# A change to a kernel

A Trainium2 kernel in Tile. Each change is traced through the code before it is run; then its result is given, and at the end why.

## The inputs

From the reference program:

~~~python
D_MODEL = 1024
BATCH = 1
SEQ = 512
DEPTH = 2
N_EVEN = (DEPTH + 1) // 2
N_ODD = DEPTH // 2
EPS = 1e-6
NEG = -1e30
TINY = 1e-30
Q_BLOCK = 128
D_FF = 2816
NUM_BUCKETS = 32
MAX_DISTANCE = 2048
N_BIAS_COLS = 16
MLA_HEADS = 8
MLA_Q_RANK = 256
MLA_KV_RANK = 128
MLA_NOPE = 64
MLA_ROPE = 32
MLA_V = 64
MLA_QK_DIM = MLA_NOPE + MLA_ROPE
ROPE_THETA = 10000.0
DIL_PATTERNS = ((128, 1), (512, 4), (2048, 16))
DIL_HEADS_PER_GROUP = 4
DIL_HEADS = DIL_HEADS_PER_GROUP * len(DIL_PATTERNS)
DIL_HEAD_DIM = 64
DIL_BIAS_COL0 = 0
SWA_HEADS = 8
SWA_KV_HEADS = 2
SWA_HEAD_DIM = 64
SWA_WINDOW = 128
SWA_BIAS_COL0 = 0
NSA_HEADS = 8
NSA_KV_HEADS = 2
NSA_HEAD_DIM = 64
NSA_CMP_LEN = 32
NSA_CMP_STRIDE = 16
NSA_CMP_HIDDEN = 128
NSA_SLC_BLOCK = 64
NSA_TOP_N = 16
NSA_WINDOW = 512
NSA_FORCE = 1e6
NSA_BIAS_COL0 = 8
AB_MLA_COLS = MLA_Q_RANK + MLA_KV_RANK + MLA_ROPE
AB_DIL_COLS = 3 * DIL_HEADS * DIL_HEAD_DIM
AB_IN = AB_MLA_COLS + AB_DIL_COLS
CD_IN = CD_SWA_COLS + CD_NSA_COLS
~~~

The reference program's inputs, by name, type and shape:

~~~text
x: float32 [1, 512, 1024]
rel_bias: float32 [32, 16]
ffn1_norm: float32 [2, 1024]
ffn1_w_gate: float32 [2, 1024, 2816]
ffn1_w_up: float32 [2, 1024, 2816]
ffn1_w_down: float32 [2, 2816, 1024]
mix_norm: float32 [2, 1024]
ffn2_norm: float32 [2, 1024]
ffn2_w_gate: float32 [2, 1024, 2816]
ffn2_w_up: float32 [2, 1024, 2816]
ffn2_w_down: float32 [2, 2816, 1024]
ab_w_in: float32 [1, 1024, 2720]
mla_q_a_norm: float32 [1, 256]
mla_w_q_b: float32 [1, 256, 768]
mla_kv_a_norm: float32 [1, 128]
mla_w_kv_b: float32 [1, 128, 1024]
mla_q_norm: float32 [1, 96]
mla_k_norm: float32 [1, 96]
dil_q_norm: float32 [1, 64]
dil_k_norm: float32 [1, 64]
ab_w_out: float32 [1, 768, 1024]
cd_w_in: float32 [1, 1024, 2072]
swa_q_norm: float32 [1, 64]
swa_k_norm: float32 [1, 64]
swa_sinks: float32 [1, 8]
nsa_q_norm: float32 [1, 64]
nsa_k_norm: float32 [1, 3, 64]
nsa_cmp_pos: float32 [1, 2, 32, 64]
nsa_cmp_w1: float32 [1, 2, 2048, 128]
nsa_cmp_w2: float32 [1, 2, 128, 64]
cd_w_out: float32 [1, 1024, 1024]
~~~

## The kernel

This version passes the check below. Parts that the changes do not touch are left out, as marked.

~~~python
import math
from contextlib import ExitStack
import numpy as np
import concourse.bass as bass
import concourse.tile as tile
from concourse import mybir
F32 = mybir.dt.float32
F32R = mybir.dt.float32r
AF = mybir.ActivationFunctionType
OP = mybir.AluOpType
AX = mybir.AxisListType
T = 512
D = 1024
KT = D // 128
# ... lines 15 to 17 left out
EPS = 1e-6
CONSTS = ("perm", "imask", "cs", "rgain", "lgain", "dgain", "mgain", "sgain", "ngain", "sinks", "cpos", "cw2", "cbig", "cok")
# ... lines 20 to 22 left out
FAMS = {"F0": (256, (0, 4), 1, lambda d: (d >= 0) & (d <= 128)),
        "F1": (128, (4, 8), 4, lambda d: d >= 0),
        "F2": (128, (8, 12), 4, lambda d: (d >= 0) & (d % 4 == 0)),
# ... lines 26 to 33 stand in the diff
        self.tc, self.nc, self.A = tc, tc.nc, A
        self.pu = ctx.enter_context(tc.tile_pool(name="pu", bufs=1))
        self.pw = ctx.enter_context(tc.tile_pool(name="pw", bufs=1))
        self.pc = ctx.enter_context(tc.tile_pool(name="pc", bufs=1))
        self.sm = ctx.enter_context(tc.tile_pool(name="sm", bufs=1))
        self.pd = ctx.enter_context(tc.tile_pool(name="pd", bufs=1, space=bass.MemoryType.DRAM))
        self.pp = ctx.enter_context(tc.tile_pool(name="pp", bufs=1, space=bass.MemoryType.PSUM))
        nc, c = self.nc, self.pc
# ... lines 42 to 47 left out
        self.mhalf = c.tile([128, 1], F32, name="mhalf")
        nc.gpsimd.memset(self.mhalf, -0.5)
    def consts(self):
        nc, c, A = self.nc, self.pc, self.A
# ... lines 52 to 63 left out
    def u(self, tag, name, dt=F32):
        return self.pu.tile([128, 512], dt, name=name, tag=tag, bufs=UNITS[tag])
    def ps(self, tag, name, dt=F32):
        return self.pp.tile([128, 512], dt, name=name, tag=tag, bufs=BANKS[tag])
    def small(self, shape, name, bufs=2):
        return self.sm.tile(shape, F32, name=name, tag=name, bufs=bufs)
    def mid(self, shape, name):
        return self.sm.tile(shape, F32, name=name, tag="mid", bufs=4)
    def load(self, src):
        a, b = src.shape[1:]
        raw = self.pw.tile([128, a * b], F32, name="raw", tag="raw", bufs=3)
        self.nc.sync.dma_start(raw, src.rearrange("p a b -> p (a b)"))
        return raw
    def weight(self, src):
        nc = self.nc
        a, b = src.shape[1:]
        raw = self.load(src)
        hi = self.pw.tile([128, a * b], F32R, name="whi", tag="whi", bufs=2)
        lo = self.pw.tile([128, a * b], F32R, name="wlo", tag="wlo", bufs=2)
# ... lines 83 to 92 left out
    def mm3(self, p, terms):
        for n, (w, x) in enumerate(terms):
            self.nc.tensor.matmul(p, lhsT=w, rhs=x, start=n == 0, stop=n == len(terms) - 1)
    def split(self, src, hi, lo, scale=None):
        nc = self.nc
        if scale is None:
            nc.scalar.copy(hi, src)
            nc.vector.tensor_tensor(lo, src, hi.bitcast(F32), OP.subtract)
        else:
            nc.scalar.activation(hi, src, AF.Copy, scale=scale)
            nc.vector.scalar_tensor_tensor(lo, src, scale, hi.bitcast(F32), OP.mult, OP.subtract)
    def norm_tile(self, j, d):
        nc = self.nc
        x = self.x[d]
        hi, lo = self.u("xm", "xh", F32R), self.u("xm", "xl", F32R)
        self.split(x, hi, lo, self.gn[:, j, d:d + 1])
        self.xg.append((hi, lo))
        if d == 0:
            self.sq = self.u("z", "sqa")
            nc.gpsimd.tensor_tensor(self.sq, x, x, OP.mult)
        else:
            t = self.u("z", "sqt")
            nc.gpsimd.tensor_tensor(t, x, x, OP.mult)
            nc.gpsimd.tensor_tensor(self.sq, self.sq, t, OP.add)
# ... lines 117 to 129 left out
    def norm_bcast(self):
# ... lines 131 to 135 left out
        p = self.ps("t", "prb")
        nc.tensor.matmul(p, lhsT=self.ones, rhs=dg, start=True, stop=True)
        rb = self.u("z", "rb")
        nc.scalar.copy(rb, p)
        return rb
    def ffn(self, li, nj, out=None, setup=False):
        nc = self.nc
# ... lines 143 to 149 stand in the diff
                w = self.weights(gu[f], 4)
                pg, pu = self.ps("s", "pg"), self.ps("t", "pu")
                for p, o in ((pg, 0), (pu, 128)):
                    self.mm3(p, [(w[k][x][:, o:o + 128], xg[k][y]) for k in range(KT) for x, y in TERMS])
                if rb is None:
# ... lines 155 to 161 left out
                ah, al = self.u(atags[n], "ah", F32R), self.u(atags[n + 1], "al", F32R)
                self.split(tu, ah, al)
                a.append((ah, al))
            if setup and not half:
                self.consts()
# ... lines 167 to 173 stand in the diff
                    if nj is not None:
                        self.norm_tile(nj, d)
                    if out is not None:
                        nc.sync.dma_start(out[:, d, :], self.x[d])
    def load_x(self):
        nc = self.nc
        self.x, self.xg = [], []
        for d in range(KT):
# ... lines 182 to 186 left out
    def bias_build(self):
# ... lines 188 to 190 left out
        self.bias = {}
        for name, (c, cols, dist, ok) in FAMS.items():
# ... lines 193 to 197 left out
            for lo in range(0, m, 400):
                hi = min(lo + 400, m)
                w = hi - lo
                oh, mk, v = self.u("z", "oh"), self.u("z", "mk"), self.u("z", "bv")
# ... lines 202 to 206 left out
                nc.sync.dma_start(dr[:, :, lo:hi], v[:n, None, :w].to_broadcast([n, 128, w]))
    def bias_load(self, name, h0, n, dst):
        dr = self.bias[name]
        c = FAMS[name][0]
        m = c + 127
        src = bass.AP(tensor=dr.tensor, offset=dr.offset + h0 * 128 * m + 127,
                      ap=[[m - 1, 128], [128 * m, n], [1, c]])
        self.nc.sync.dma_start(dst.rearrange("p (h c) -> p h c", c=c), src)
# ... lines 215 to 221 stand in the diff
            w = self.weight(src[:, ks[0]:ks[-1] + 1])
            for i in range(4):
                for k in ks:
                    for a, b in TERMS:
                        self.nc.tensor.matmul(ps[i][:, :n], lhsT=sel(self.xg[k][b], i), rhs=w[a][:, k - k0],
# ... lines 227 to 250 stand in the diff
        nc.scalar.activation(s, s, AF.Exp, bias=st, scale=-1.0, accum_out=ss)
    def qk(self, d, q, terms, start, cols):
        for n, (a, b) in enumerate(terms):
            self.nc.tensor.matmul(d, lhsT=a[:, q * 128:(q + 1) * 128], rhs=b[:, cols[0]:cols[1]],
                                  start=start and n == 0, stop=n == len(terms) - 1, skip_group_check=True)
    def full_scores(self, terms, bias):
        st, ss = self.small([128, 4], "st", 4), self.small([128, 4], "ss", 4)
        b0, b1, b2 = (self.ps("s", "s%d" % n) for n in range(3))
# ... lines 259 to 266 stand in the diff
        return e, ss
# ... lines 268 to 304 stand in the diff
        half = lambda x, i: x[i // 2][:, (i % 2) * 256:(i % 2) * 256 + 256]
        e = [half(us, i) for i in range(4)]
        for i in range(4):
            k0 = max(i - 1, 0) * 128
            self.qk(half(banks, i), i, terms, i % 2 == 0, (k0, k0 + 256))
            if i % 2:
                for j in (i - 1, i):
                    d = half(banks, j)
                    if j == 0:
                        self.scores(d[:, 0:128], e[0][:, 128:256], bias[:, 128:256], st[0], ss[0], init)
                    else:
# ... lines 316 to 346 stand in the diff
        res = lambda x, i: x.rearrange("p (s a) -> p a s", a=4)[:, i, :]
        rn, rr = self.norm_scale(), self.norm_scale(res)
        zm = [self.u("z", "zm") for _ in range(4)]
        zr = self.small([128, 4, 32], "zr", 1)
        zqk = [[self.u("z", "zqk") for _ in range(4)] for _ in range(3)]
        zv = [[self.u("z", "zv") for _ in range(2)] for _ in range(3)]
        def put(dst, lo, w, i, p, r=rn):
            nc.scalar.activation(dst, p[:, lo:lo + w], AF.Copy, scale=r[:, i:i + 1])
# ... lines 355 to 367 left out
        def emit_qk(g, half):
            def em(i, p):
                put(zqk[g][i][:, half * 256:half * 256 + 256], 0, 256, i, p, rr)
            return em
        def emit_v(g):
            def em(i, p):
                put(zv[g][i // 2][:, (i % 2) * 256:(i % 2) * 256 + 256], 0, 256, i, p, rr)
            return em
# ... lines 376 to 421 stand in the diff
                nc.tensor.matmul(p[:, :32], lhsT=self.perm[:, 0, a], rhs=spm[:, a].rearrange("p i n -> p (i n)"),
                                 start=a == 0, stop=a == 3)
            nc.vector.tensor_copy(al[:, :, :, 1:3, :].rearrange("p i t g e -> p i t (g e)"),
                                  p[:, :32].rearrange("p (i t n) -> p i t n", i=4, t=2))
            mm = self.small([128, 4, 2], "mm")
            nc.vector.tensor_reduce(mm, al[:, :, 0].rearrange("p i g e -> p i e g"), AX.X, OP.min)
            dd = self.small([128, 4, 3, 2], "dd")
            nc.vector.tensor_tensor(dd, mm[:, :, None, :].to_broadcast([128, 4, 3, 2]), al[:, :, 0], OP.subtract)
# ... lines 430 to 434 left out
            nc.vector.tensor_tensor(dd, dd, mm[:, :, None, :].to_broadcast([128, 4, 3, 2]), OP.mult)
            p = self.ps("t", "pst")
            for a in range(4):
                nc.tensor.matmul(p[:, a * 16:a * 16 + 16], lhsT=self.perm[:, 1, a],
                                 rhs=dd[:, :, 1:3, :].rearrange("p i g e -> p i (g e)"),
                                 start=a == 0, stop=a == 3, skip_group_check=True)
            wm = self.mid([128, 4, 4, 4], "wm")
            nc.vector.tensor_tensor(wm, p[:, :64].rearrange("p (a i n) -> p a i n", a=4, i=4),
# ... lines 443 to 489 stand in the diff
        nat = lambda x, i: x[:, i * 128:(i + 1) * 128]
        ss = self.small([128, 3, 4], "lss", 1)
        for i in range(4):
            for n, v in enumerate((zm[i][:, 0:256], zm[i][:, 256:384], zr[:, i])):
                t = self.u("t", "sq")
                nc.vector.scalar_tensor_tensor(t[:, :v.shape[1]], v, 1.0, v, OP.mult, OP.mult,
                                               accum_out=ss[:, n, i:i + 1])
# ... lines 497 to 499 left out
        ssr = self.small([128, 4], "lssr", 1)
# ... lines 501 to 512 left out
        for n in range(2):
            for s in range(2):
                nc.vector.tensor_tensor(tab[:, n, s], self.cs[:, s],
                                        self.rgain[:, n, s, None, :].to_broadcast([128, 4, 32]), OP.mult)
        kr = self.small([128, 4, 32], "kr", 1)
        kt = self.mid([128, 4, 32], "krt")
        nc.vector.tensor_tensor(kr, zr, tab[:, 1, 0], OP.mult)
        nc.vector.tensor_tensor(kt[:, :, 0:16], zr[:, :, 16:32], tab[:, 1, 1, :, 0:16], OP.mult)
        nc.vector.tensor_tensor(kt[:, :, 16:32], zr[:, :, 0:16], tab[:, 1, 1, :, 16:32], OP.mult)
        nc.vector.tensor_tensor(kr, kr, kt, OP.add)
# ... lines 523 to 567 stand in the diff
                    h = 2 * pr + e
# ... lines 569 to 585 stand in the diff
        r = self.norm_scale()
        nat = lambda x, i: x[:, i * 128:(i + 1) * 128]
        two = lambda x, i: x[i // 2][:, (i % 2) * 256:(i % 2) * 256 + 256]
        zc = [self.u("z", "zc") for _ in range(4)]
        znq = [self.u("z", "znq") for _ in range(4)]
        znk = [self.u("z", "znk") for _ in range(2)]
        znv = [self.u("z", "znv") for _ in range(2)]
# ... lines 593 to 611 left out
        nc.scalar.activation(gate, gate, AF.Exp, scale=-1.0)
        nc.vector.tensor_scalar(gate, gate, 1.0, None, OP.add)
        nc.vector.reciprocal(gate, gate)
        gates = gate.rearrange("p i (h b) -> p i h b", b=3)
        kch, kcl, vbd = self.compress(zc)
# ... lines 617 to 623 stand in the diff
        for t in range(2):
            fu = [self.u("z", "fu") for _ in range(2)]
            fv = [f[:, :496].rearrange("p (m g c) -> p m g c", m=8, g=2) for f in fu]
            for g in range(2):
                p = self.ps("t", "pct")
# ... lines 629 to 631 left out
                for l in range(2):
                    es = slice(64 * l, 64 * l + 64)
# ... lines 634 to 660 left out
        jk, ss = self.mid([64, 64], "kcj"), self.small([64, 1], "kcs", 1)
        nc.vector.tensor_copy(kc[:, 0], p[:64, :64])
        nc.vector.scalar_tensor_tensor(jk, kc[:, 0], 1.0, kc[:, 0], OP.mult, OP.mult, accum_out=ss)
        nc.vector.tensor_scalar(ss, ss, 1.0 / 64, EPS, OP.mult, OP.add)
        nc.gpsimd.tensor_tensor(ss, ss, self.mhalf[:64], OP.pow)
        nc.vector.tensor_scalar(kc[:, 1], kc[:, 0], ss, None, OP.mult)
        nc.vector.tensor_copy(kc[:, 0], kc[:, 1])
        p = self.ps("t", "pkt")
        nc.tensor.transpose(p[:, :64], kc.rearrange("p a e -> p (a e)"), self.ident[:64, :64])
# ... lines 670 to 678 stand in the diff
            nc.vector.tensor_copy(y, gl[1][:, g, None, :].to_broadcast([128, 4, 32]))
            p = self.ps("t", "pvc")
            nc.tensor.matmul(p[:, :64], lhsT=y.rearrange("p a c -> p (a c)"), rhs=self.cw2[:, 1], start=True,
                             stop=True)
# ... lines 683 to 696 stand in the diff
    def stack_t(self, st, h):
        p = self.ps("t", "pqt", F32R)
        self.transposes(p, [((128, i * 128), st[i][:, h * 128:(h + 1) * 128]) for i in range(4)])
        q = self.u("qk", "qst", F32R)
        self.nc.scalar.copy(q, p.bitcast(F32))
        return q
    def key_t(self, kd, n, gain):
        p = self.ps("t", "pkt")
        self.transposes(p, [((128, i * 128), kd[i][:, n * 128:(n + 1) * 128]) for i in range(4)])
# ... lines 706 to 737 stand in the diff
                for h in range(4):
                    o = i * 128 + h * 32
                    for n, k in enumerate((kch, kcl)):
                        nc.tensor.matmul(p[:, o:o + 32], lhsT=qs[h][:, i * 128:(i + 1) * 128],
                                         rhs=k[:, g * 32:g * 32 + 32], start=i == 0 and h == 0 and n == 0,
                                         stop=n == 1, skip_group_check=True)
            e = self.u("e", "ec")
            ev = e.rearrange("p (i h c) -> p i h c", i=4, h=4)
            pv = p.rearrange("p (i h c) -> p i h c", i=4, h=4)
# ... lines 747 to 751 left out
            nc.vector.tensor_tensor(ev, ev, m[:, :, :, None].to_broadcast([128, 4, 4, 32]), OP.subtract)
            nc.scalar.activation(e, e, AF.Exp, scale=-1.0)
            for i in range(4):
                nc.vector.tensor_tensor(ev[:, i], ev[:, i], self.cok[:, i, None, :].to_broadcast([128, 4, 32]),
                                        OP.mult)
            nc.vector.tensor_reduce(m, ev, AX.X, OP.add)
            nc.vector.tensor_scalar(m, m, 1e-30, None, OP.max)
# ... lines 759 to 768 stand in the diff
                    self.bias_load("F4", 4 * g + h, 1, nb)
                    for b in range(2):
                        ex, sm = self.full_scores([(qs[h], ks[b][0]), (qs[h], ks[b][1])], nb)
# ... lines 772 to 797 stand in the diff
                self.bias_load("F3", 4 * g + 2 * j, 2, nb)
                for f in range(2):
                    h = 4 * g + 2 * j + f
                    q = self.stack_t(st, 2 * j + f)
                    s = self.small([128, 3, 4], "ws", 4)
                    col = lambda n: [s[:, n, i:i + 1] for i in range(4)]
                    ex = self.band_scores([(q, k[0]), (q, k[1])], nb[:, f * 256:f * 256 + 256], col(0), col(1),
                                          self.sinks[:, 1, h:h + 1])
                    nc.scalar.activation(s[:, 2], s[:, 0], AF.Exp, bias=self.sinks[:, 0, h:h + 1], scale=1.0)
                    nc.vector.tensor_tensor(s[:, 1], s[:, 1], s[:, 2], OP.add)
# ... lines 808 to 818 stand in the diff
    u = up.reshape(KT, 128, NF, 128).transpose(2, 1, 0, 3)
    d = down.reshape(2, HF, 128, KT, 128).transpose(0, 3, 2, 1, 4)
    return np.concatenate([g, u], -1), d
def pack(i):
    A = {}
    A["xT"] = i["x"][0].T.reshape(KT, 128, T).transpose(1, 0, 2)
# ... lines 825 to 836 left out
    oh, mk = [], []
    for c, _, dist, ok in FAMS.values():
# ... lines 839 to 865 left out
    A["qb"] = i["mla_w_q_b"][0].reshape(2, 128, 2, 384).transpose(2, 1, 0, 3)
    kv = i["mla_w_kv_b"][0].reshape(128, 2, 4, 2, 64).transpose(1, 0, 3, 2, 4)
    A["kvb"] = kv.reshape(2, 128, 1, 512)
    A["lgain"] = np.concatenate([i["mla_q_a_norm"][0], i["mla_kv_a_norm"][0]]).reshape(3, 128).T
    qg, kg = i["mla_q_norm"][0], i["mla_k_norm"][0]
    one = np.ones(32, f32)
    A["mgain"] = np.stack([np.concatenate([qg[:64], one]), np.concatenate([kg[:64], one])], 1)
# ... lines 873 to 879 stand in the diff
    for n, t in enumerate(([kc, vc], [nq[:, :256]], [nq[:, 256:]], [ks, kw], [vs, vw, ng], [sq[:, :256]],
                           [sq[:, 256:]], [sk, sv])):
        t = np.concatenate(t, 1)
        A["cd%d" % n] = t.reshape(KT, 128, t.shape[1]).transpose(1, 0, 2)
# ... lines 884 to 886 left out
    A["cpos"] = i["nsa_cmp_pos"][0].reshape(2, 16, 128).transpose(2, 0, 1)
    A["cw1"] = i["nsa_cmp_w1"][0].reshape(2, 16, 128, 128).transpose(0, 2, 1, 3)
    A["cw2"] = i["nsa_cmp_w2"][0].transpose(1, 0, 2)
    tok = np.arange(4)[None, :, None] * 128 + p[:, None, None]
    c = np.arange(32)[None, None, :]
# ... lines 892 to 898 stand in the diff
        t = Trunk(ctx, tc, A)
# ... lines 900 to 911 left out
    A = {k[3:]: nc.dram_tensor(k, v.shape, mybir.dt.from_np(v.dtype), kind="ExternalInput").ap()
         for k, v in arrays.items()}
# ... lines 914 to 919 left out
~~~

## The check

Each version is built for the chip and then run in the instruction-level simulator with its race detector on. The run must end, and the outputs must be finite and agree with the reference within bounds. A version can fail by a data race, a semaphore race, a deadlock, NaN or inf, wrong values, a read of memory that it has not written, or a refusal by the build. The simulator fills memory that was never written with NaN and refuses most reads of bytes that still belong to an earlier tile. Tile gives a tile its slot at its first write; tiles of one tag take their slots in the order in which the code first writes them, while other ready work may be reordered; a deadlock over slots is found when the kernel is built. The race detector takes semaphore waits and drains, with what follows from them, as order. Queue order serves between TensorE's matmuls and transposes, except in the row-tile case below; on another engine it does not order a compute instruction's write after an earlier compute instruction's read, whatever the distance. It also counts as data races, when nothing orders them, two engines on one PSUM bank and 32-partition quadrant, reads included; two matmuls from different row tiles of one tiling mode into one bank and quadrant; and two Pool instructions in which different Q7 cores both read or both write the same 16 partitions, the cores being counted from each operand's start partition. A wait on an engine's compute instruction covers its earlier compute instructions. Most reads of SBUF or PSUM bytes last written under another tensor's name are refused, padding included.

## Change 1, to the kernel above

~~~diff
--- before.py
+++ after.py
@@ -26,8 +26,8 @@
         "F3": (256, (0, 8), 1, lambda d: (d >= 0) & (d < 128)),
         "F4": (512, (8, 16), 1, lambda d: d >= 0)}
 FOFF = dict(zip(FAMS, np.cumsum([0] + [f[0] + 127 for f in FAMS.values()]).tolist()))
-UNITS = {"x": 8, "xm": 16, "z": 26, "o": 8, "qk": 8, "e": 8, "t": 8}
-BANKS = {"s": 3, "t": 3, "o": 2}
+UNITS = {"x": 8, "xm": 16, "z": 26, "o": 8, "qk": 6, "e": 9, "t": 6}
+BANKS = {"s": 3, "t": 2, "o": 1, "z": 2}
 TERMS = ((0, 0), (1, 0), (0, 1))
 class Trunk:
     def __init__(self, ctx, tc, A):
@@ -143,7 +143,7 @@
         gu, dn = self.A["gu"][li], self.A["dn"][li]
         xg, rb = self.xg, None
         self.xg = []
-        atags = ["o"] * 8 + ["qk"] * 8 + ["e"] * 6
+        atags = ["o"] * 8 + ["e"] * 9 + ["qk"] * 5
         for half in range(2):
             a = []
             for f in range(half * HF, (half + 1) * HF):
@@ -167,7 +167,7 @@
                 self.bias_build()
             for d in range(KT):
                 w = self.weights(dn[half, d], 6)
-                p = self.ps("o", "py")
+                p = self.ps("z", "py")
                 self.mm3(p, [(w[f][i], a[f][j]) for f in range(HF) for i, j in TERMS])
                 nc.vector.scalar_tensor_tensor(self.x[d], p, 0.5, self.x[d], OP.mult, OP.add)
                 if half:
@@ -215,7 +215,7 @@
     def proj(self, src, sel, emit):
         n = src.shape[2]
         self.turn = not getattr(self, "turn", False)
-        ps = [self.ps(t, "pz") for t in ("ttto" if self.turn else "ssso")]
+        ps = [self.ps(t, "pz") for t in ("zztt" if self.turn else "ssso")]
         per = 1024 // n
         for k0 in range(0, KT, per):
             ks = range(k0, min(k0 + per, KT))
@@ -227,24 +227,41 @@
                                               start=k == 0 and a == b, stop=k == KT - 1 and b == 1)
                 if ks[-1] == KT - 1:
                     emit(i, ps[i][:, :n])
-    def head_norm(self, z, dst=None):
-        nc = self.nc
-        h, w = z.shape[1:]
-        t = self.u("t", "sq")
-        tv = t[:, :h * w].rearrange("p (a b) -> p a b", a=h)
-        nc.scalar.activation(tv, z, AF.Square)
-        r = self.small([128, 8], "hr", 4)[:, :h]
-        nc.vector.tensor_reduce(r, tv, AX.X, OP.add)
+    def head_norm(self, zs, dst=None):
+        nc = self.nc
+        h, w = zs[0].shape[1:]
+        r = self.small([128, 4, 8], "hr", 3)[:, :, :h]
+        for i, z in enumerate(zs):
+            t = self.u("t", "sq")
+            tv = t[:, :h * w].rearrange("p (a b) -> p a b", a=h)
+            if i % 2:
+                nc.scalar.activation(tv, z, AF.Square)
+            else:
+                nc.gpsimd.tensor_tensor(tv, z, z, OP.mult)
+            nc.vector.tensor_reduce(r[:, i], tv, AX.X, OP.add)
         self.rsq(r, r, w)
-        if dst is None:
-            nc.vector.tensor_tensor(z, z, r[:, :, None].to_broadcast([128, h, w]), OP.mult)
-        else:
-            nc.vector.tensor_tensor(dst, z[:, :, None, :].to_broadcast([128, h, 2, w]),
-                                    r[:, :, None, None].to_broadcast([128, h, 2, w]), OP.mult)
+        for i, z in enumerate(zs):
+            if dst is None:
+                nc.vector.tensor_tensor(z, z, r[:, i, :, None].to_broadcast([128, h, w]), OP.mult)
+            else:
+                nc.vector.tensor_tensor(dst[i], z[:, :, None, :].to_broadcast([128, h, 2, w]),
+                                        r[:, i, :, None, None].to_broadcast([128, h, 2, w]), OP.mult)
     def transposes(self, p, blocks):
         for o, s in blocks:
             self.nc.tensor.transpose(p[:o[0], o[1]:o[1] + 128], s,
                                      self.identr if s.dtype == F32R else self.ident)
+    def copy(self, dst, src, scale=None):
+        nc = self.nc
+        self.flip = not getattr(self, "flip", False)
+        if self.flip:
+            if scale is None:
+                nc.scalar.copy(dst, src)
+            else:
+                nc.scalar.activation(dst, src, AF.Copy, scale=scale)
+        elif scale is None:
+            nc.vector.tensor_copy(dst, src)
+        else:
+            nc.vector.tensor_scalar(dst, src, scale, None, OP.mult)
     def scores(self, sp, s, nbias, st, ss, init=3e38):
         nc = self.nc
         nc.vector.tensor_tensor_reduce(s, sp, nbias, 1.0, init, OP.add, OP.min, st)
@@ -259,8 +276,10 @@
         dst = [b0[:, 0:256], b0[:, 256:512], b1[:, :384], b2]
         u0, u1, u2 = (self.u("e", "e%d" % n) for n in range(3))
         e = [u0[:, 0:128], u0[:, 256:512], u1[:, :384], u2]
+        least = 256 if terms[0][0].dtype == F32R else 0
         for i in (3, 2, 0, 1):
-            self.qk(dst[i], i, terms, i != 1, (0, max(256, 128 * (i + 1))))
+            w = max(least, 128 * (i + 1))
+            self.qk(dst[i][:, :w], i, terms, i != 1, (0, w))
             for j in ((), (0, 1), (2,), (3,))[i]:
                 w = 128 * (j + 1)
                 self.scores(dst[j][:, :w], e[j], bias[:, 512 - w:], st[:, j:j + 1], ss[:, j:j + 1])
@@ -268,37 +287,33 @@
     def scale_rows(self, e, w):
         self.nc.gpsimd.tensor_scalar(e, e, w, 1.0, OP.mult, OP.mult)
     def pt(self, blocks):
-        nc = self.nc
         p = self.ps("t", "pt")
-        self.transposes(p, [((128, o), v) for o, v in blocks])
-        lo, hi = blocks[0][0], blocks[-1][0] + 128
-        h, l = self.u("t", "th", F32R), self.u("t", "tl", F32R)
-        if lo:
-            nc.gpsimd.memset(h[:, :lo].bitcast(F32), 0.0)
-            nc.gpsimd.memset(l[:, :lo].bitcast(F32), 0.0)
-        self.split(p[:, lo:hi], h[:, lo:hi], l[:, lo:hi])
-        return h, l
-    def pv(self, o, terms, first, last):
-        terms = [(v[x], t[y][:, f:g], q) for v, t, (f, g), q in terms for x, y in TERMS]
-        for n, (v, m, q) in enumerate(terms):
-            self.nc.tensor.matmul(o[:, q:q + m.shape[1]], lhsT=v, rhs=m, start=first and n == 0,
-                                  stop=last and n == len(terms) - 1, skip_group_check=True)
+        self.transposes(p, [((128, n * 128), v) for n, v in enumerate(blocks)])
+        t = self.u("t", "th")
+        n = len(blocks) * 128
+        self.copy(t[:, :n], p[:, :n])
+        return t
+    def pv(self, o, v, t, start, stop):
+        self.nc.tensor.matmul(o, lhsT=v, rhs=t, start=start, stop=stop, skip_group_check=True)
     def full_pv(self, o, v, e, rs, first, last):
         for i in range(4):
             self.scale_rows(e[i], rs[:, i:i + 1])
         blk = lambda j, i: e[i][:, j * 128:(j + 1) * 128]
-        a = self.pt([(128 * i, blk(0, i)) for i in range(4)])
-        self.pv(o, [(v[0], a, (0, 512), 0)], first, False)
-        b = self.pt([(128 * i - 128, blk(1, i)) for i in range(1, 4)])
-        self.pv(o, [(v[1], b, (0, 384), 128)], False, False)
-        c = self.pt([(128, blk(3, 3)), (256, blk(2, 2)), (384, blk(2, 3))])
-        self.pv(o, [(v[2], c, (256, 512), 256), (v[3], c, (0, 256), 256)], False, last)
-    def band_pv(self, o, v, e, first, last):
+        a = self.pt([blk(0, i) for i in range(4)])
+        self.pv(o, v[0], a, first, False)
+        b = self.pt([blk(1, i) for i in range(1, 4)])
+        self.pv(o[:, 128:], v[1], b[:, 0:384], False, False)
+        c = self.pt([blk(2, 2), blk(2, 3), blk(3, 3)])
+        self.pv(o[:, 256:], v[2], c[:, 0:256], False, False)
+        self.pv(o[:, 384:], v[3], c[:, 256:384], False, last)
+    def band_pv(self, o, v, e, last):
         blk = lambda j, i: e[i][:, 128:256] if i == j else e[i][:, 0:128]
-        a = self.pt([(0, blk(0, 0)), (128, blk(0, 1)), (256, blk(1, 1)), (384, blk(1, 2))])
-        self.pv(o, [(v[0], a, (0, 256), 0), (v[1], a, (256, 512), 128)], first, False)
-        b = self.pt([(128, blk(3, 3)), (256, blk(2, 2)), (384, blk(2, 3))])
-        self.pv(o, [(v[2], b, (256, 512), 256), (v[3], b, (0, 256), 256)], False, last)
+        a = self.pt([blk(0, 0), blk(0, 1), blk(1, 1), blk(1, 2)])
+        self.pv(o[:, 0:256], v[0], a[:, 0:256], True, False)
+        self.pv(o[:, 128:384], v[1], a[:, 256:512], False, False)
+        b = self.pt([blk(2, 2), blk(2, 3), blk(3, 3)])
+        self.pv(o[:, 256:512], v[2], b[:, 0:256], False, False)
+        self.pv(o[:, 384:512], v[3], b[:, 256:384], False, last)
     def band_scores(self, terms, bias, st, ss, init=3e38):
         banks = [self.ps("s", "s0"), self.ps("s", "s1")]
         us = [self.u("e", "e0"), self.u("e", "e1")]
@@ -316,31 +331,35 @@
                         self.scores(d, e[j], bias, st[j], ss[j], init)
         return e
     def tile_scores(self, terms, bias, st, ss):
-        banks = [self.ps("s", "s0"), self.ps("s", "s1")]
-        u = self.u("e", "e0")
+        nc = self.nc
+        p, u = self.ps("s", "s0"), self.u("e", "e0")
         e = [u[:, i * 128:(i + 1) * 128] for i in range(4)]
         for i in range(4):
-            k0 = min(i, 2) * 128
-            self.qk(banks[i // 2][:, (i % 2) * 256:(i % 2) * 256 + 256], i, terms, i % 2 == 0, (k0, k0 + 256))
-            if i % 2:
-                for j in (i - 1, i):
-                    f = (j % 2) * 256 + (128 if j == 3 else 0)
-                    self.scores(banks[j // 2][:, f:f + 128], e[j], bias, st[j], ss[j])
+            self.qk(p[:, i * 128:(i + 1) * 128], i, terms, i == 0, (i * 128, (i + 1) * 128))
+        for i in range(4):
+            nc.vector.tensor_tensor_reduce(e[i], p[:, i * 128:(i + 1) * 128], bias, 1.0, 3e38, OP.add, OP.min,
+                                           st[:, i:i + 1])
+        mx = self.small([128, 4], "mx")
+        nc.vector.tensor_scalar(mx, st, -1.0, None, OP.mult)
+        uv = u.rearrange("p (i k) -> p i k", i=4)
+        nc.gpsimd.tensor_tensor(uv, uv, mx[:, :, None].to_broadcast([128, 4, 128]), OP.add)
+        nc.scalar.activation(u, u, AF.Exp, scale=-1.0)
+        nc.vector.tensor_reduce(ss, uv, AX.X, OP.add)
         return e
-    def out_proj(self, src, feats, nj):
+    def out_proj(self, src, feats, nj, tag="o"):
         self.xg = []
         nf = len(feats)
-        fs = []
-        for f in feats:
-            h, l = self.u("qk", "oh", F32R), self.u("e", "ol", F32R)
-            self.split(f, h, l)
-            fs.append((h, l))
         for d in range(KT):
             w = self.weights(src[d], nf)
-            p = self.ps("o", "py")
-            self.mm3(p, [(w[f][a], fs[f][b]) for f in range(nf) for a, b in TERMS])
+            p = self.ps("z", "py")
+            self.mm3(p, [(w[f][a], feats[f][b]) for f in range(nf) for a, b in TERMS])
             self.nc.vector.tensor_tensor(self.x[d], p, self.x[d], OP.add)
-            self.norm_tile(nj, d)
+            if nj is not None:
+                self.norm_tile(nj, d)
+    def feature(self, o, tag):
+        h, l = self.u(tag, "oh", F32R), self.u(tag, "ol", F32R)
+        self.split(o, h, l)
+        return h, l
     def mix0(self, nj):
         nc, A = self.nc, self.A
         nat = lambda x, i: x[:, i * 128:(i + 1) * 128]
@@ -376,46 +395,43 @@
         for g in (1, 2):
             for n, em in enumerate((emit_qk(g, 0), emit_qk(g, 1), emit_v(g))):
                 self.proj(A["abp%d" % (3 * g - 3 + n)], res, em)
-        fd = self.dilated(zqk, zv)
-        fm = self.latent(zm, zr)
-        self.out_proj(A["abo"], fm + fd, nj)
+        f = self.dilated(zqk, zv) + self.latent(zm, zr)
+        self.out_proj(A["abo0"], f[:4], None)
+        self.out_proj(A["abo1"], f[4:], nj)
     def dilated(self, zqk, zv):
         nc = self.nc
         feats = []
+        mk = self.imask
         for g in range(3):
-            for i in range(4):
-                self.head_norm(zqk[g][i].rearrange("p (h e) -> p h e", h=8))
-        mk = self.imask
+            self.head_norm([z.rearrange("p (h e) -> p h e", h=8) for z in zqk[g]])
         for pr in range(2):
             b0, b1 = self.u("z", "b0"), self.u("z", "b1")
             self.bias_load("F0", 2 * pr, 2, b0)
             self.bias_load("F1", 2 * pr, 2, b1[:, 0:256])
             self.bias_load("F2", 2 * pr, 2, b1[:, 256:512])
             al = self.small([128, 4, 2, 3, 2], "al")
-            sp = self.small([128, 4, 8], "sp")
+            sp = self.small([128, 8, 4], "sp")
             ex = {}
             for g in range(3):
                 pq, pk = self.ps("t", "pqt"), self.ps("t", "pkt")
                 self.transposes(pq, [((128, i * 128), zqk[g][i][:, pr * 128:pr * 128 + 128]) for i in range(4)])
                 self.transposes(pk, [((128, i * 128), zqk[g][i][:, 256 + pr * 128:384 + pr * 128])
                                      for i in range(4)])
-                qh, ql, kh, kl = (self.u("qk", n, F32R) for n in ("qth", "qtl", "kth", "ktl"))
-                self.split(pq, qh, ql)
-                self.split(pk, kh, kl, self.dgain[:, 0:1])
+                q, k = self.u("qk", "qt"), self.u("qk", "kt")
+                self.copy(q, pq)
+                self.copy(k, pk, self.dgain[:, 0:1])
                 for e in range(2):
                     es = slice(64 * e, 64 * e + 64)
-                    terms = [(qh[es], kh[es]), (qh[es], kl[es]), (ql[es], kh[es])]
                     if g == 0:
-                        ex[g, e] = self.band_scores(terms, b0[:, e * 256:e * 256 + 256],
+                        ex[g, e] = self.band_scores([(q[es], k[es])], b0[:, e * 256:e * 256 + 256],
                                                     [al[:, i, 0, 0, e:e + 1] for i in range(4)],
                                                     [al[:, i, 1, 0, e:e + 1] for i in range(4)])
                     else:
                         n = 2 * (g - 1) + e
-                        ex[g, e] = self.tile_scores(terms, b1[:, n * 128:n * 128 + 128],
-                                                    [sp[:, i, n:n + 1] for i in range(4)],
-                                                    [sp[:, i, 4 + n:5 + n] for i in range(4)])
+                        ex[g, e] = self.tile_scores([(q[es], k[es])], b1[:, n * 128:n * 128 + 128], sp[:, n],
+                                                    sp[:, 4 + n])
             spm = self.mid([128, 4, 4, 8], "spm")
-            nc.vector.tensor_tensor(spm, sp[:, :, None, :].to_broadcast([128, 4, 4, 8]),
+            nc.vector.tensor_tensor(spm, sp.rearrange("p n a -> p a n")[:, :, None, :].to_broadcast([128, 4, 4, 8]),
                                     mk[:, None, :, None].to_broadcast([128, 4, 4, 8]), OP.mult)
             p = self.ps("t", "pst")
             for a in range(4):
@@ -443,47 +459,23 @@
                                     mk[:, None, :, None].to_broadcast([128, 4, 4, 4]), OP.mult)
             wp = self.small([128, 4, 4], "wp")
             nc.vector.tensor_reduce(wp, wm.rearrange("p a i n -> p a n i"), AX.X, OP.add)
-            v0 = []
-            for n in range(2):
-                hl = [self.u("xm", "pv", F32R) for _ in range(2)]
-                dst = []
-                for v in hl:
-                    w = v[:, :384].rearrange("p (a b e) -> p a b e", a=2, b=3)
-                    nc.gpsimd.memset(w[:, :, 1].bitcast(F32), 0.0)
-                    dst.append(w[:, :, 0:3:2])
-                self.split(zv[0][n].rearrange("p (a h e) -> p a h e", a=2, e=64)[:, :, 2 * pr:2 * pr + 2], *dst)
-                v0 += [[v[:, ii * 192:ii * 192 + 192] for v in hl] for ii in range(2)]
             o = self.ps("o", "po")
+            val = lambda g, i, e: zv[g][i // 2][:, (i % 2) * 256 + pr * 128 + e * 64:
+                                               (i % 2) * 256 + pr * 128 + e * 64 + 64]
             for e in range(2):
+                oe = o[64 * e:64 * e + 64]
                 for i in range(4):
                     x = ex[0, e][i]
                     self.scale_rows(x[:, 128:256] if i == 0 else x, dd[:, i, 0, e:e + 1])
-                self.band_pv(o, [[x[:, 64 * e:64 * e + 128] for x in v] for v in v0], ex[0, e], e == 0, e == 1)
-            oc = self.u("o", "oc")
-            nc.scalar.copy(oc, o)
-            ob = [self.ps("s", "po1"), self.ps("s", "po2")]
-            for g in (1, 2):
-                vh, vl = self.u("xm", "dvh", F32R), self.u("xm", "dvl", F32R)
-                for n in range(2):
-                    self.split(zv[g][n].rearrange("p (a c) -> p a c", a=2)[:, :, pr * 128:pr * 128 + 128],
-                               *(v[:, n * 256:n * 256 + 256].rearrange("p (a c) -> p a c", a=2) for v in (vh, vl)))
-                for e in range(2):
+                self.band_pv(oe, [val(0, i, e) for i in range(4)], ex[0, e], False)
+                for g in (1, 2):
                     for i in range(4):
                         self.scale_rows(ex[g, e][i], wp[:, i, (g - 1) * 2 + e:(g - 1) * 2 + e + 1])
-                for b in range(2):
-                    t = self.pt([((2 * ii + e) * 128, ex[g, e][2 * b + ii]) for ii in range(2) for e in range(2)])
-                    for ii in range(2):
-                        i = 2 * b + ii
-                        self.pv(ob[b], [([v[:, i * 128:(i + 1) * 128] for v in (vh, vl)], t,
-                                         (ii * 256, ii * 256 + 256), ii * 256)], g == 1 and ii == 0, g == 2)
-            ocv = oc.rearrange("p (s a) -> p a s", a=4)
-            for b in range(2):
-                for e in range(2):
-                    es = slice(64 * e, 64 * e + 64)
-                    nc.vector.tensor_tensor(ocv[es, 2 * b:2 * b + 2],
-                                            ob[b][es].rearrange("p (a e s) -> p a e s", a=2, e=2)[:, :, e],
-                                            ocv[es, 2 * b:2 * b + 2], OP.add)
-            feats.append(oc)
+                    t = self.pt(ex[g, e])
+                    for i in range(4):
+                        self.pv(oe.rearrange("p (s a) -> p a s", a=4)[:, i], val(g, i, e),
+                                t[:, i * 128:(i + 1) * 128], False, g == 2 and i == 3)
+            feats.append(self.feature(o, "o"))
         return feats
     def latent(self, zm, zr):
         nc, A = self.nc, self.A
@@ -523,45 +515,44 @@
         cmask = self.u("z", "cmask")
         nc.sync.dma_start(cmask, A["cmask"])
         feats = []
+        heads = lambda x, w: x[:, :4 * w].rearrange("p (h e) -> p h e", h=4)
         for half in range(2):
             wq, wkv = self.weight(A["qb"][half]), self.weight(A["kvb"][half])
-            qn, kn, vv = [], [], []
+            qn, kn, vv = [], [], [self.u("xm", "vv") for _ in range(2)]
+            s8, r8 = self.small([128, 4, 8], "ms"), self.small([128, 4, 8], "mr")
             for i in range(4):
-                pq, pk = self.ps("o", "pq"), self.ps("o", "pk")
+                pq, pk = self.ps("z", "pq"), self.ps("z", "pk")
                 self.mm3(pq[:, :384], [(nat(lat[k][b], i), wq[a][:, k]) for k in range(2) for a, b in TERMS])
                 self.mm3(pk, [(nat(lat[2][b], i), wkv[a][:, 0]) for a, b in TERMS])
-                heads = lambda x, w: x[:, :4 * w].rearrange("p (h e) -> p h e", h=4)
                 q, k = self.u("xm", "qn"), self.u("xm", "kn")
-                s8, r8 = self.small([128, 8], "ms"), self.small([128, 8], "mr")
-                nc.scalar.activation(q[:, :384], pq[:, :384], AF.Square)
-                nc.vector.tensor_reduce(s8[:, :4], heads(q, 96), AX.X, OP.add)
-                nc.scalar.activation(k[:, :256], pk[:, :256], AF.Square)
-                nc.vector.tensor_reduce(s8[:, 4:], heads(k, 64), AX.X, OP.add)
-                nc.vector.tensor_scalar(r8[:, :4], s8[:, :4], 1.0 / 96, EPS, OP.mult, OP.add)
-                nc.vector.tensor_scalar(r8[:, 4:], s8[:, 4:], ssr[:, i:i + 1], 1.0 / 96, OP.add, OP.mult)
-                nc.gpsimd.tensor_tensor(r8, r8, self.mhalf.to_broadcast([128, 8]), OP.pow)
                 qv, kv = heads(q, 96), heads(k, 96)
-                nc.vector.tensor_tensor(qv, heads(pq, 96), r8[:, :4, None].to_broadcast([128, 4, 96]), OP.mult)
-                nc.vector.tensor_tensor(kv[:, :, :64], heads(pk, 64), r8[:, 4:, None].to_broadcast([128, 4, 64]),
+                nc.scalar.copy(q[:, :384], pq[:, :384])
+                nc.scalar.copy(kv[:, :, :64], heads(pk, 64))
+                nc.vector.tensor_copy(vv[i // 2][:, (i % 2) * 256:(i % 2) * 256 + 256], pk[:, 256:])
+                t = self.u("t", "sq")
+                nc.gpsimd.tensor_tensor(heads(t, 96), qv, qv, OP.mult)
+                nc.vector.tensor_reduce(s8[:, i, :4], heads(t, 96), AX.X, OP.add)
+                t = self.u("t", "sq")
+                nc.gpsimd.tensor_tensor(heads(t, 64), kv[:, :, :64], kv[:, :, :64], OP.mult)
+                nc.vector.tensor_reduce(s8[:, i, 4:], heads(t, 64), AX.X, OP.add)
+                nc.vector.tensor_scalar(r8[:, i, 4:], s8[:, i, 4:], ssr[:, i:i + 1], 1.0 / 96, OP.add, OP.mult)
+                qn.append(qv)
+                kn.append(kv)
+            nc.vector.tensor_scalar(r8[:, :, :4], s8[:, :, :4], 1.0 / 96, EPS, OP.mult, OP.add)
+            nc.gpsimd.tensor_tensor(r8, r8, self.mhalf[:, :, None].to_broadcast([128, 4, 8]), OP.pow)
+            for i in range(4):
+                qv, kv = qn[i], kn[i]
+                nc.vector.tensor_tensor(qv, qv, r8[:, i, :4, None].to_broadcast([128, 4, 96]), OP.mult)
+                nc.vector.tensor_tensor(kv[:, :, :64], kv[:, :, :64], r8[:, i, 4:, None].to_broadcast([128, 4, 64]),
                                         OP.mult)
                 nc.gpsimd.tensor_tensor(kv[:, :, 64:], kr[:, i, None, :].to_broadcast([128, 4, 32]),
-                                        r8[:, 4:, None].to_broadcast([128, 4, 32]), OP.mult)
+                                        r8[:, i, 4:, None].to_broadcast([128, 4, 32]), OP.mult)
                 t = self.mid([128, 4, 32], "rp")
                 bc = lambda s, a, b: tab[:, 0, s, i, None, a:b].to_broadcast([128, 4, b - a])
                 nc.gpsimd.tensor_tensor(t[:, :, 0:16], qv[:, :, 80:96], bc(1, 0, 16), OP.mult)
                 nc.gpsimd.tensor_tensor(t[:, :, 16:32], qv[:, :, 64:80], bc(1, 16, 32), OP.mult)
                 nc.gpsimd.tensor_tensor(qv[:, :, 64:], qv[:, :, 64:], bc(0, 0, 32), OP.mult)
                 nc.gpsimd.tensor_tensor(qv[:, :, 64:], qv[:, :, 64:], t, OP.add)
-                hl = [self.u("xm", n, F32R) for n in ("vh", "vl")]
-                dst = []
-                for v in hl:
-                    w = v[:, :384].rearrange("p (a b e) -> p a b e", a=2, b=3)
-                    nc.gpsimd.memset(w[:, :, 1].bitcast(F32), 0.0)
-                    dst.append(w[:, :, 0:3:2])
-                self.split(pk[:, 256:].rearrange("p (a b e) -> p a b e", a=2, b=2), *dst)
-                qn.append(qv)
-                kn.append(kv)
-                vv.append(hl)
             for pr in range(2):
                 o = self.ps("o", "po")
                 for e in range(2):
@@ -569,17 +560,16 @@
                     pq, pk = self.ps("t", "pqt"), self.ps("t", "pkt")
                     self.transposes(pq, [((96, i * 128), qn[i][:, h]) for i in range(4)])
                     self.transposes(pk, [((96, i * 128), kn[i][:, h]) for i in range(4)])
-                    qh, ql, kh, kl = (self.u("qk", n, F32R)[:96] for n in ("qth", "qtl", "kth", "ktl"))
-                    self.split(pq[:96], qh, ql, self.mgain[:, 0:1])
-                    self.split(pk[:96], kh, kl)
-                    ex, sm = self.full_scores([(qh, kh), (qh, kl), (ql, kh)], cmask)
+                    q, k = self.u("qk", "qt")[:96], self.u("qk", "kt")[:96]
+                    self.copy(q, pq[:96], self.mgain[:, 0:1])
+                    self.copy(k, pk[:96])
+                    ex, sm = self.full_scores([(q, k)], cmask)
                     rs = self.small([128, 4], "rs")
                     nc.vector.reciprocal(rs, sm)
-                    b = pr * 192 + e * 64
-                    self.full_pv(o, [[x[:, b:b + 128] for x in v] for v in vv], ex, rs, e == 0, e == 1)
-                oc = self.u("o", "oc")
-                nc.scalar.copy(oc, o)
-                feats.append(oc)
+                    self.full_pv(o[64 * e:64 * e + 64],
+                                 [vv[i // 2][:, (i % 2) * 256 + h * 64:(i % 2) * 256 + h * 64 + 64] for i in range(4)],
+                                 ex, rs, True, True)
+                feats.append(self.feature(o, "o" if half == 0 else "z"))
         return feats
     def mix1(self, nj):
         nc, A = self.nc, self.A
@@ -617,7 +607,8 @@
         fn = self.selected(znq, [two(znk, i) for i in range(4)], [two(znv, i) for i in range(4)], gates, kch, kcl,
                            vbd)
         fs = self.window(zsq, [two(zskv, i) for i in range(4)])
-        self.out_proj(A["cdo"], fs + fn, nj)
+        self.out_proj(A["cdo0"], fn, None)
+        self.out_proj(A["cdo1"], fs, nj)
     def compress(self, zc):
         nc, A = self.nc, self.A
         gl = []
@@ -670,9 +661,8 @@
         kch = self.sm.tile([128, 64], F32R, name="kch", tag="kch", bufs=1)
         kcl = self.sm.tile([128, 64], F32R, name="kcl", tag="kcl", bufs=1)
         self.split(p[:, :64], kch, kcl, self.ngain[:, 1:2])
-        vh, vl = self.u("z", "vbh", F32R), self.u("z", "vbl", F32R)
-        nc.gpsimd.memset(vh.bitcast(F32), 0.0)
-        nc.gpsimd.memset(vl.bitcast(F32), 0.0)
+        vb = self.u("z", "vb")
+        nc.gpsimd.memset(vb, 0.0)
         vbd = {}
         for g in range(2):
             y = self.mid([128, 4, 32], "gr")
@@ -683,14 +673,14 @@
             for h in range(4):
                 rs = slice(32 * h, 32 * h + 32)
                 o = (2 * g + h // 2) * 128 + (h % 2) * 64
-                self.split(p[rs, :64], vh[rs, o:o + 64], vl[rs, o:o + 64])
+                nc.vector.tensor_copy(vb[rs, o:o + 64], p[rs, :64])
             for j in range(2):
                 o = (2 * g + j) * 128
-                vbd[g, j] = [v[:, o:o + 128] for v in (vh, vl)]
+                vbd[g, j] = vb[:, o:o + 128]
         return kch, kcl, vbd
     def stack(self, z, h0, n):
         nc = self.nc
-        s = self.u("z", "qst", F32R)
+        s = self.u("xm", "qst", F32R)
         v = s[:, :n * 128].rearrange("p (h a e) -> p h a e", h=n, a=2)
         self.split(z[:, h0 * 64:(h0 + n) * 64].rearrange("p (h e) -> p h e", h=n), v[:, :, 0], v[:, :, 1])
         return s
@@ -706,32 +696,17 @@
         h, l = self.u("qk", "kth", F32R), self.u("qk", "ktl", F32R)
         self.split(p, h, l, gain)
         return h, l
-    def val_pad(self, zs, o, tag):
-        nc = self.nc
-        r = []
-        for n in range(2):
-            hl = [self.u(tag, "vp", F32R) for _ in range(2)]
-            for ii in range(2):
-                dst = []
-                for v in hl:
-                    w = v[:, ii * 192:ii * 192 + 192].rearrange("p (b e) -> p b e", b=3)
-                    nc.gpsimd.memset(w[:, 0:3:2].bitcast(F32), 0.0)
-                    dst.append(w[:, 1])
-                self.split(zs[2 * n + ii][:, o:o + 64], *dst)
-                r.append([v[:, ii * 192:ii * 192 + 192] for v in hl])
-        return r
     def selected(self, zq, zk, zv, gates, kch, kcl, vbd):
         nc = self.nc
-        kd, feats = [], []
-        for i in range(4):
-            self.head_norm(zq[i].rearrange("p (h e) -> p h e", h=8))
-            t = self.u("z", "kd")
-            self.head_norm(zk[i].rearrange("p (h e) -> p h e", h=4), t.rearrange("p (h a e) -> p h a e", h=4, a=2))
-            kd.append(t)
+        feats = []
+        self.head_norm([z.rearrange("p (h e) -> p h e", h=8) for z in zq])
+        kd = [self.u("z", "kd") for _ in range(4)]
+        self.head_norm([z.rearrange("p (h e) -> p h e", h=4) for z in zk],
+                       [t.rearrange("p (h a e) -> p h a e", h=4, a=2) for t in kd])
         for g in range(2):
             st = [self.stack(zq[i], 4 * g, 4) for i in range(4)]
             ks = [self.key_t(kd, 2 * b + g, self.ngain[:, 2 + b:3 + b]) for b in range(2)]
-            vs = [self.val_pad(zv, b * 128 + g * 64, "xm") for b in range(2)]
+            vs = [[z[:, b * 128 + g * 64:b * 128 + g * 64 + 64] for z in zv] for b in range(2)]
             qs = [self.stack_t(st, h) for h in range(4)]
             p = self.ps("s", "pc")
             for i in range(4):
@@ -759,10 +734,10 @@
             nc.vector.reciprocal(m, m)
             nc.vector.tensor_tensor(m, m, gates[:, :, 4 * g:4 * g + 4, 0], OP.mult)
             nc.vector.tensor_tensor(ev, ev, m[:, :, :, None].to_broadcast([128, 4, 4, 32]), OP.mult)
-            pc = self.pt([(i * 128, e[:, i * 128:(i + 1) * 128]) for i in range(4)])
+            pc = self.pt([e[:, i * 128:(i + 1) * 128] for i in range(4)])
             for j in range(2):
                 o = self.ps("o", "po")
-                self.pv(o, [(vbd[g, j], pc, (0, 512), 0)], True, False)
+                self.pv(o, vbd[g, j], pc, True, False)
                 for f in range(2):
                     h = 2 * j + f
                     nb = self.u("z", "b4")
@@ -772,26 +747,20 @@
                         rs = self.small([128, 4], "rs")
                         nc.vector.reciprocal(rs, sm)
                         nc.vector.tensor_tensor(rs, rs, gates[:, :, 4 * g + h, 1 + b], OP.mult)
-                        c = 64 - 64 * f
-                        self.full_pv(o, [[x[:, c:c + 128] for x in v] for v in vs[b]], ex, rs, False,
-                                     f == 1 and b == 1)
-                oc = self.u("o", "oc")
-                nc.scalar.copy(oc, o)
-                feats.append(oc)
+                        self.full_pv(o[64 * f:64 * f + 64], vs[b], ex, rs, False, b == 1)
+                feats.append(self.feature(o, "o"))
         return feats
     def window(self, zq, zkv):
         nc = self.nc
-        kd, feats = [], []
-        for i in range(4):
-            self.head_norm(zq[i].rearrange("p (h e) -> p h e", h=8))
-            t = self.u("z", "kd")
-            self.head_norm(zkv[i][:, 0:128].rearrange("p (h e) -> p h e", h=2),
-                           t[:, :256].rearrange("p (h a e) -> p h a e", h=2, a=2))
-            kd.append(t)
+        feats = []
+        self.head_norm([z.rearrange("p (h e) -> p h e", h=8) for z in zq])
+        kd = [self.u("z", "kd") for _ in range(4)]
+        self.head_norm([z[:, 0:128].rearrange("p (h e) -> p h e", h=2) for z in zkv],
+                       [t[:, :256].rearrange("p (h a e) -> p h a e", h=2, a=2) for t in kd])
         for g in range(2):
             st = [self.stack(zq[i], 4 * g, 4) for i in range(4)]
             k = self.key_t(kd, g, self.sgain[:, 1:2])
-            v = self.val_pad(zkv, 128 + g * 64, "xm")
+            v = [z[:, 128 + g * 64:192 + g * 64] for z in zkv]
             for j in range(2):
                 o = self.ps("o", "po")
                 nb = self.u("z", "b3")
@@ -808,11 +777,8 @@
                     nc.vector.reciprocal(s[:, 1], s[:, 1])
                     for i in range(4):
                         self.scale_rows(ex[i][:, 128:256] if i == 0 else ex[i], s[:, 1, i:i + 1])
-                    c = 64 - 64 * f
-                    self.band_pv(o, [[x[:, c:c + 128] for x in vt] for vt in v], ex, f == 0, f == 1)
-                oc = self.u("o", "oc")
-                nc.scalar.copy(oc, o)
-                feats.append(oc)
+                    self.band_pv(o[64 * f:64 * f + 64], v, ex, True)
+                feats.append(self.feature(o, "z"))
         return feats
 def pack_ffn(gate, up, down):
     g = gate.reshape(KT, 128, NF, 128).transpose(2, 1, 0, 3)
@@ -873,7 +839,8 @@
     rg = np.stack([np.stack([v[64:], np.concatenate([v[80:], v[64:80]])]) for v in (qg, kg)])
     A["rgain"] = np.broadcast_to(rg, (128, 2, 2, 32))
     A["dgain"] = np.stack([np.tile(i["dil_q_norm"][0], 2), np.tile(i["dil_k_norm"][0], 2)], 1)
-    A["abo"] = i["ab_w_out"][0].reshape(6, 128, KT, 128).transpose(2, 1, 0, 3)
+    wo = i["ab_w_out"][0].reshape(6, 128, KT, 128).transpose(2, 1, 0, 3)
+    A["abo"] = [wo[:, :, [4, 5, 0, 1]], wo[:, :, 2:4]]
     w = i["cd_w_in"][0]
     o = np.cumsum([0, 512, 128, 128, 512] + [128] * 6 + [24])
     sq, sk, sv, nq, kc, vc, ks, vs, kw, vw, ng = (w[:, o[n]:o[n + 1]] for n in range(11))
@@ -892,7 +859,10 @@
     ok = (c < 31) & (c * 16 + 31 <= tok)
     A["cok"] = ok.astype(f32)
     A["cbig"] = np.where(ok, 0.0, BIG).astype(f32)
-    A["cdo"] = i["cd_w_out"][0].reshape(8, 128, KT, 128).transpose(2, 1, 0, 3)
+    wo = i["cd_w_out"][0].reshape(8, 128, KT, 128).transpose(2, 1, 0, 3)
+    A["cdo"] = [wo[:, :, 4:], wo[:, :, :4]]
+    for n in ("abo", "cdo"):
+        A[n + "0"], A[n + "1"] = A.pop(n)
     return {k: np.ascontiguousarray(v) for k, v in A.items()}
 def build(tc, A, out):
     with ExitStack() as ctx:
~~~

### Trace

1. The hunks in order.
 - UNITS: "qk" 8→6, "e" 8→9, "t" 8→6. BANKS: "t" 3→2, "o" 2→1, new "z" 2.
 - ffn: atags reordered; py moves to "z". proj: tags "zztt" / "ssso".
 - head_norm takes lists; `hr` becomes [128,4,8]. New `copy` alternates ScalarE and VectorE.
 - full_scores: narrower widths for fp32. pt returns one fp32 tile; pv is a single fp32 matmul.
 - full_pv and band_pv write 64-partition halves of o. tile_scores uses one bank and batched exp.
 - out_proj takes ready hi/lo features and runs in two calls; `feature` splits from PSUM.
 - dilated, latent, compress, selected and window are adapted; stack moves to "xm".
 - Host: abo and cdo split in two.

2. PSUM total: before 3+3+2 = 8 banks; after 3+2+1+2 = 8. SBUF units: before 8+16+26+8+8+8+8 = 82; after 8+16+26+8+6+9+6 = 79. `hr` goes from 4·32 = 128 to 3·128 = 384 bytes; `ms` and `mr` grow by 192 each; mx adds 64. Three units free 6 KiB, so space closes.

3. ffn atags: 8+9+5 = 22 entries, as many as 8+8+6. HF is 2816/128/2 = 11, giving 22 units per half. Second-half tiles reuse "o", "e", "qk" after the first half's down projection has read them. Closed.

4. proj: "zztt" takes 2 z and 2 t banks; "ssso" takes 3 s and 1 o. Does each fit its count? Yes, exactly. All four are written from k=0 on, in order i=0..3 for the first ks. The emits release them. norm_scale takes a bank whose lines are partly left out, but norm_bcast uses "t", released by its own copy. If norm work were needed by the emit of a "zztt" projection while both t banks are held, a cycle would form; `rn, rr = self.norm_scale(), ...` precedes the projections in code order, so its tiles are written first. Closed.

5. Is `self.turn` parity important? Either choice fits.

6. head_norm: `r = self.small([128, 4, 8], "hr", 3)[:, :, :h]`; `self.rsq(r, r, w)` has a left-out body. It formerly received a 2-D [128,h] view and now a 3-D one. In latent the pow uses `self.mhalf.to_broadcast([128, 8])` before and `self.mhalf[:, :, None].to_broadcast([128, 4, 8])` after. Does rsq cope with rank 3? Its body lies in lines that the diff does not change and that are not printed, so the deciding line is left out. Sums: each r[:, i] is written before rsq; every element over h is written. The `sq` tile is [128,512] with h·w ≤ 512; GpSimd reads SBUF z only. Closed apart from rsq.

7. full_scores with fp32: least=0. Order i = 3,2,0,1. Widths 512, 384, 128, 256; dst[0] = b0[:,0:256][:, :128], dst[1] = b0[:,256:512]. Start flags: i=3, 2, 0 start; i=1 does not. `first_mm` on i=0 clears the whole bank's bits, so i=1 overwrites its clear columns. The score for j uses width 128(j+1): all written. For F32R, i=0 writes 256, as before. e[0] = u0[:,0:128]. Closed.

8. band_scores: unchanged. For i=0, k0=0 width 256 within K's 512. Operands q[es], k[es] start at partition 0 or 64, both operands alike. Both row tiles (K=64) write "s" banks: e=0 uses row tile 0, e=1 row tile 64. A bank of e=0 is reused only after its readers, which wait on its matmuls. Each bank belongs to one e. Closed.

9. tile_scores: start at i=0 only, four disjoint column blocks, K=64 rows. One bank, all one row tile. `st = sp[:, n]` is [128,4] contiguous; `sp[:, 4+n]` the sums. The minimum is taken with bias per i into st; mx = −st; u − st, exp(−(u−st)). Is that the same as exp(bias=st, scale −1)? exp(−u+st), and −(u+mx) = −u+st: equal. The spm rearrangement "p n a -> p a n" gives [128,4,8] indexed i,n, matching the old layout. GpSimd adds on SBUF. Closed.

10. pv into halves: `oe = o[64*e:...]`, lhsT val is [128,64], so M=64 at column tile 0 or 64, quadrants 0–1 or 2–3; K=128, so one row tile. `band_pv(oe, ..., False)` first writes o[:,0:256] with start True, clearing the bank on that half's quadrants only. Then o[:,128:384]: columns 128–255 add, 256–383 overwrite. Then 256:512 likewise, and 384:512 adds. Blocks: a holds (0,0),(0,1),(1,1),(1,2); v[1] covers queries 1,2. b holds (2,2),(2,3),(3,3). Correct.

11. Groups 1,2: target `p (s a) -> p a s` [:, i] is 128 columns at stride 4, rhs 128 wide, start False after full bank coverage. Token 4s+i: residue class i, matching `res`. Adds. A strided PSUM output in fp32 is legal. Closed.

12. selected: `self.pv(o, vbd[g,j], pc, True, False)` writes 128 partitions × 512 with start; vb is fp32, memset zero, then filled from `p[rs,:64]` into the same partitions rs. Then halves with start False add. In compress nothing else writes vb. Closed. window: band_pv of each f starts on its own quadrants. latent: each e starts on its half. Closed.

13. Precision: fp32 matmuls replace three-term F32R ones, so accuracy does not fall. Values are fp32 SBUF tiles; `zv`, `vv` "xm" are fp32. Mixed dtypes: pc fp32 with vb fp32; t fp32. identity fp32 for `pt`. All match.

14. Slots, "qk" 6: dilated uses two per g. selected: ks 2×2 = 4 from key_t, then qs 4 from stack_t: `q = self.u("qk", "qst", F32R)`. That makes 8 live tiles at once, since ks is used in full_scores for every h and qs[h] as well, both until the end of g. Tag "qk" has 6.

15. Does any qk tile die before the fourth stack_t? ks is created first (k of b=0 and b=1: h,l each = 4 slots). qs[0], qs[1] take slots 5, 6. qs[2] needs a release. ks[0][0] is read by `full_scores([(qs[h], ks[b][0]), (qs[h], ks[b][1])], nb)` for h up to 3, and these come after the compressed scores, which read `qs[h]` for all four h into p. qs[0]'s last read is its full_scores for b=1, j=0, f=0. That read could be ready without qs[2] by dataflow alone: it needs nb, ks, qs[0]. However, the "s" banks: p = ps("s","pc") is first written at i=0, h=0, using qs[0]; three "s" banks exist, and full_scores needs three.

16. The order within tags settles it. "s": pc's tile precedes the s0–s2 tiles of full_scores, which need three banks while pc holds one; pc is freed only after its matmuls with h=2 and h=3, which need qs[2]. `b0, b1, b2` take all three banks, so the third of them needs pc's bank. i=3 uses b2 and i=2 uses b1, and then i=0, 1 use b0; the last takes the bank held by pc. Matmuls i=0 and 1 read qs[0] and wait for that bank; pc waits for qs[2]; qs[2] waits for a qk slot held by qs[0] or ks. Also the "e" tile ec is first written before e0–e2 and reads pc. The cycle is closed, on every schedule.

17. Could another name for the slots break it? Before, "qk" had exactly 8 for exactly these 8, and out_proj's "oh" too. The key_t line `h, l = self.u("qk", "kth", F32R), self.u("qk", "ktl", F32R)` and the stack_t line are both printed and unchanged. The count of 8 against 6 stands.

18. window by comparison: k takes 2 and one q at a time, within 6. feature "o": dilated 2 + latent half 0's 2 pairs = 8 units in "o"; latent half 1 goes to "z". Closed.

19. Ranking: the slot cycle of steps 14–16 is certain and is found at build time, before any execution. rsq's rank is unseen and weighs little. The forecast is a deadlock over the "qk" slots in selected.

Verdict before the run: it deadlocks (chance of passing: 5 in 100).

### Result

The version deadlocked.

~~~text
DeadlockException: Deadlock detected!
Tile whi_13383 (needed by I-13385, InstTensorCopy from kernel.py::83) is waiting for a slot of tag 'whi' (without tag= or offset=, a tile's tag is its name) of pool 'pw' (bufs=2); all of that tag's slots are held by whi_13343, whi_13363.
Tile raw_13441 (needed by I-13442, InstDMACopy from kernel.py::75) is waiting for a slot of tag 'raw' (without tag= or offset=, a tile's tag is its name) of pool 'pw' (bufs=3); all of that tag's slots are held by raw_13381, raw_13401, raw_13421.
Tile qst_11726 (needed by I-11727, InstTensorCopy from kernel.py::691) is waiting for a slot of tag 'qk' of pool 'pu' (bufs=6); all of that tag's slots are held by kth_11694, kth_11703, ktl_11695, ktl_11704, qst_11712, qst_11719.
Tile s0_11799 (needed by I-11813, InstMatmult from kernel.py::271) is waiting for a slot of tag 's' of pool 'pp' (bufs=3); all of that tag's slots are held by pc_11735, s1_11800, s2_11801.
If the tiles on a line above must be live at the same time, raise bufs= for their tag or give some of them another tag.
  line 885, in kernel: with tile.TileContext(nc) as tc:
~~~

## Trying a fix

Steps 14 to 16 found this fault. `qst_11726` is qs[2]: the six 'qk' holders are four key tiles plus `qst_11712` and `qst_11719`; `pc_11735` is the bank that `s0_11799` awaits. The `whi` and `raw` lines are likely backlog. Repair: eight "qk" slots.

~~~diff
--- before.py
+++ after.py
@@ -27,5 +27,5 @@
         "F4": (512, (8, 16), 1, lambda d: d >= 0)}
 FOFF = dict(zip(FAMS, np.cumsum([0] + [f[0] + 127 for f in FAMS.values()]).tolist()))
-UNITS = {"x": 8, "xm": 16, "z": 26, "o": 8, "qk": 6, "e": 9, "t": 6}
+UNITS = {"x": 8, "xm": 16, "z": 26, "o": 8, "qk": 8, "e": 9, "t": 6}
 BANKS = {"s": 3, "t": 2, "o": 1, "z": 2}
 TERMS = ((0, 0), (1, 0), (0, 1))
~~~

Eight slots hold four key tiles and four `qst` tiles, so qs[2] and qs[3] are written and pc's bank is freed. Units become 81 against the former 82; the small tiles grow by 704 of the 2048 bytes left. The risk is a hidden shortage later: the features of `selected` fill all eight "o" slots, and the homes of zsq and zskv are not printed. That risk looks modest. Chance of passing: 82 in 100.

The patched version passed the check.

The pass confirms that eight "qk" slots cure the fault and that space and "o" suffice; the patched version was not run on a chip. It gives up the change's cut of "qk". Giving `qst` or the key tiles another tag is another place. "the bank that `s0_11799` awaits" is too narrow: any "s" bank would do, also those of `s1_11800` and `s2_11801`.

## Why change 1 failed

The rule, from the check's text: Tile gives a tile its slot at its first write, and tiles of one tag are first written in the order in which the code writes them. So a tag needs a slot for each of its tiles that must be live together. Before change 1, `UNITS` gave "qk" eight slots, exactly what `key_t` and `stack_t` need in `selected`; nothing else protected these lines.

On a chip. The build stops while the instructions are being ordered, so no program exists and nothing reaches a chip.

The trace in hindsight. The forecast before the first run was right. Steps 14 and 15 decided it, and their count of eight live tiles against six slots holds. Only "both until the end of g" in step 14 is too wide for `qs`: `qs[0]` is last read in its own `full_scores` for b=1, as step 15 says, and the count does not depend on it.

Step 16 is false in "so the third of them needs pc's bank". The loop in `full_scores` scores `j` = 3 directly after `i` = 3, so the bank of s2 could be freed for s0. What blocks that score is likely the "e" order, which the step mentions only as an addition; the first write of `ec` lies in left-out lines.

Step 6 left `rsq` on a rank-3 view open, its body not printed; the pass of the patched version settles that it works in the simulator.

To carry over. When a change lowers the slot count of a tag, count for each function the tiles of that tag that must be live together, including those made by unchanged helpers such as `key_t` and `stack_t`.
